# A change to a kernel

A Trainium2 kernel in Tile for eight cores. Each change is traced through the code before it is run; then its result is given, and at the end why.

## The inputs

From the reference program:

~~~python
D_MODEL = 2048
BATCH = 1
SEQ = 256
DEPTH = 1
N_HEADS = 16
HEAD_DIM = 128
D_LIN = N_HEADS * HEAD_DIM
CONV_QKV = 4
CHUNK = 64
POOL_WINDOWS = (2, 4, 8, 16)
N_POOL_GROUPS = len(POOL_WINDOWS)
D_POOL = D_MODEL
POOL_GROUP_DIM = D_POOL // N_POOL_GROUPS
D_FF = 5632
CONV_FFN = 3
EPS = 1e-6
D_IN_PROJ = 4 * D_LIN + 2 * N_HEADS + D_POOL + 2 * D_MODEL
kernel_name = "hybrid_gdn_pool_convglu_trunk"
_drawn_inputs = setup_float32
def setup_float32(seed: int = 0) -> dict:
    key = jax.random.key(0)
    ks = jax.random.split(key, 20)
    f32 = jnp.float32
    def nrm(k, shape, scale):
        return jax.random.normal(k, shape, f32) * scale
    def gain(k, shape):
        return 1.0 + 0.02 * jax.random.normal(k, shape, f32)
    x = jax.random.normal(ks[0], (BATCH, SEQ, D_MODEL), f32)
    a_init = jax.random.uniform(ks[4], (DEPTH, N_HEADS), f32, 1.0, 16.0)
    dt = jnp.exp(jax.random.uniform(ks[5], (DEPTH, N_HEADS), f32, np.log(1e-3), np.log(1e-1)))
    dt_bias = dt + jnp.log(-jnp.expm1(-dt))
    return {
        "x": x,
        "norm_mix_w": gain(ks[1], (DEPTH, D_MODEL)),
        "w_in": nrm(ks[2], (DEPTH, D_MODEL, D_IN_PROJ), D_MODEL ** -0.5),
        "conv_qkv_w": nrm(ks[3], (DEPTH, CONV_QKV, 3 * D_LIN), CONV_QKV ** -0.5),
        "a_log": jnp.log(a_init),
        "dt_bias": dt_bias,
        "gdn_norm_w": gain(ks[6], (DEPTH, HEAD_DIM)),
        "pool_w": nrm(ks[7], (DEPTH, N_POOL_GROUPS, POOL_GROUP_DIM, POOL_GROUP_DIM), POOL_GROUP_DIM ** -0.5),
        "pool_scale": gain(ks[8], (DEPTH, D_POOL)),
        "w_out": nrm(ks[9], (DEPTH, D_MODEL, D_MODEL), D_MODEL ** -0.5),
        "norm_ffn_w": gain(ks[10], (DEPTH, D_MODEL)),
        "w_up": nrm(ks[11], (DEPTH, D_MODEL, 2 * D_FF), D_MODEL ** -0.5),
        "conv_ffn_w": nrm(ks[12], (DEPTH, CONV_FFN, D_FF), CONV_FFN ** -0.5),
        "conv_ffn_b": nrm(ks[13], (DEPTH, D_FF), 0.02),
        "w_down": nrm(ks[14], (DEPTH, D_FF, D_MODEL), D_FF ** -0.5),
        "norm_final_w": gain(ks[15], (D_MODEL,)),
    }
def setup_float32(seed=0):
    import zlib
    import numpy as np
    out = dict(_drawn_inputs(seed))
    spreads = {}
    factors = {'norm_mix_w': 3.73,
     'gdn_norm_w': 26.761,
     'pool_scale': 22.147,
     'norm_ffn_w': 15.191,
     'conv_ffn_b': 21.378,
     'norm_final_w': 7.545}
    for name, (base, spread) in spreads.items():
        noise = np.random.default_rng([zlib.crc32(name.encode()), seed]).standard_normal(out[name].shape)
        drawn = base * np.exp(spread * noise) if base else spread * noise
        out[name] = __import__('jax').numpy.asarray(drawn.astype(out[name].dtype))
    for name, factor in factors.items():
        out[name] = (out[name] * factor).astype(out[name].dtype)
    return out
def setup_inputs():
    return {k: jnp.asarray(v).astype(jnp.bfloat16) for k, v in setup_float32(0).items()}
~~~

## The kernel

This version passes the check below. Parts that the changes do not touch are left out, as marked.

~~~python
import numpy as np
import ml_dtypes
import concourse.bass as bass
from concourse import mybir
AL = mybir.AluOpType
AF = mybir.ActivationFunctionType
BF = mybir.dt.bfloat16
F32 = mybir.dt.float32
I32 = mybir.dt.int32
EPS = 1e-6
G8 = [list(range(8))]
AX8 = ("core_a", "core_b", "hbm")
# ... lines 13 to 32 left out
    triu = (i[:, None] <= i[None, :]).astype(np.float32)
    lev = np.full((128, 128), 99.0, np.float32)
    for li, s in enumerate(NL):
        lev[negmask(s).T != 0] = li
    cb = lev.astype(ml_dtypes.bfloat16)
    pm = np.zeros((8, 128, 386), np.float32)
# ... lines 39 to 48 left out
def kernel(tc, ins, outs):
    nc = tc.nc
    V, S, P, T, SY = nc.vector, nc.scalar, nc.gpsimd, nc.tensor, nc.sync
# ... lines 52 to 62 left out
    ):
        def pj(shape, dt=F32, name="pj"):
            return pp.tile(shape, dt, name=name, tag="pj", bufs=3)
        def ch(shape, dt=F32, name="ch"):
            return pp.tile(shape, dt, name=name, tag="ch", bufs=3)
        def gd(shape, dt=F32, name="gd"):
            return pp.tile(shape, dt, name=name, tag="gd", bufs=2)
        xt = [sb.tile([128, 2048], BF, name=f"xt{b}", tag="b4", bufs=7) for b in range(2)]
        idt = sb.tile([128, 384], BF, name="idt")
        ident, triu, ones = idt[:, 0:128], idt[:, 128:256], idt[:, 256:384]
        triuE = idt[:, 128:384]
        nwr = sb.tile([16, 128], BF, name="nwr")
        rows = sb.tile([5, 128], BF, name="rows")
        adt = sb.tile([128, 4], BF, name="adt")
        cwr = sb.tile([4, 3, 256], BF, name="cwr", tag="rw")
        SY.dma_start(out=idt[:], in_=id_d[:, :])
        S.dma_start(out=nwr[:], in_=ins["norm_mix_w"][0].rearrange("(k p) -> k p", p=128))
# ... lines 80 to 89 left out
        pid_p = P.partition_id()
        pid_v = V.partition_id()
# ... lines 92 to 99 left out
        arE = arena("arE", 8192, "E")
        arK = arena("arK", 3976, "K")
        nmt = arK[:, 3080:3976].rearrange("p (l c) -> p l c", l=7)
# ... lines 103 to 109 left out
        def wseg(t, slot, off, pieces=4):
# ... lines 111 to 113 left out
        wk = wseg(arA, 0, pid * 256 + 2048)
        SY.dma_start(out=cwr[:], in_=ins["conv_qkv_w"][0].rearrange("t (s r) -> t s r", s=3)[:, :, bass.ds(pid * 256, 256)])
        wba = view(arK, 0, 32)
# ... lines 117 to 119 left out
        wpp = wseg(arA, 1, pid * 256 + 8224)
        cb = arK[:, 512:640]
        SY.dma_start(out=cb, in_=cb_d[:, :])
        pmt = arK[:, 640:1026]
        SY.dma_start(out=pmt, in_=pm_d[bass.ds(pid, 1), :, :].rearrange("o p c -> (o p) c"))
        wq = wseg(arA, 2, pid * 256)
        wv = wseg(arB, 0, pid * 256 + 4096)
# ... lines 127 to 129 left out
        plw = view(arK, 1544, 256, 4)
        SY.dma_start(out=plw, in_=ins["pool_w"][0, 0].rearrange("(k p) c -> p k c", p=128))
        wz = wseg(arC, 0, pid * 256 + 6144)
        wga = wseg(arC, 1, pid * 256 + 10272)
        wgb = wseg(arC, 2, pid * 256 + 12320)
        xo = view(arK, 2568, 256, 2)
        fwr = sb.tile([4, 704], BF, name="fwr", tag="rw")
# ... lines 137 to 145 left out
        def load_up():
            t = arena("aru", 12288, "A")
            late["u"] = view(t, 0, 704)
            wload(late["u"], w_up, bass.ds(pid * 704 + 5632, 704), 704, 16)
# ... lines 150 to 164 left out
        lev = cb[:, 0:128]
# ... lines 166 to 169 left out
        onec = sb.tile([128, 1], BF, name="onec")
        V.memset(onec[:], 1.0)
        raw = sb.tile([128, 3, 2, 259], BF, name="raw")
# ... lines 173 to 175 left out
        def rsqrt(src, n, name):
# ... lines 177 to 188 left out
        def rpow(src, n, name):
            y = sb.tile([128, n], F32, name=f"rp_{name}")
            P.tensor_tensor(out=y[:], in0=src, in1=mhalf[:].to_broadcast([128, n]), op=AL.pow)
            return y
        def hilo(src, n, name):
            hl = sb.tile([128, 2, n], BF, name=f"hl_{name}")
            V.tensor_copy(out=hl[:, 0], in_=src)
            V.tensor_tensor(out=hl[:, 1], in0=src, in1=hl[:, 0], op=AL.subtract)
            return hl
        pv = gd([128, 16], BF, name="pv")
        T.transpose(out=pv[:], in_=nwr[:, :], identity=ident[0:16, 0:16])
        nw = sb.tile([128, 16], F32, name="nw")
        V.tensor_copy(out=nw[:], in_=pv[:])
# ... lines 202 to 208 stand in the diff
                bs = slice(b * 128, (b + 1) * 128)
                for g in range(2):
                    pt = (ch if b == 1 and g == 1 else pj)([128, 8, 128], BF, name="pt")
                    for k in range(8):
                        T.transpose(out=pt[:, k, :], in_=xt[b][:, (g * 8 + k) * 128:(g * 8 + k + 1) * 128], identity=ident)
                    if b == 0 or g == 0:
                        V.tensor_tensor(out=hT[:, g * 8:g * 8 + 8, bs], in0=pt[:], in1=nw[:, g * 8:g * 8 + 8].unsqueeze(2).to_broadcast([128, 8, 128]), op=AL.mult)
                    else:
# ... lines 217 to 222 stand in the diff
                T.transpose(out=pc[:, (s * 2 + h) * 4:(s * 2 + h) * 4 + 4], in_=cwr[:, s, h * 128:(h + 1) * 128], identity=ident[0:4, 0:4])
        cwv = sb.tile([128, 24], BF, name="cwv")
        V.tensor_copy(out=cwv[:], in_=pc[:])
        dg = arE[:, 0:3072].rearrange("p (a b) -> p a b", b=128)
        def build_dg(s):
            P.tensor_tensor(
                out=dg[:, s * 8:(s + 1) * 8, :],
                in0=ident.unsqueeze(1).to_broadcast([128, 8, 128]),
# ... lines 231 to 484 stand in the diff
        def half_post(ps, b, name):
            sc = sb.tile([128, 2, 128], BF, name=f"sc_{name}", tag="sc", bufs=2)
            V.tensor_tensor(out=sc[:], in0=ps[:], in1=rB[:, b * 128:(b + 1) * 128].unsqueeze(1).to_broadcast([128, 2, 128]), op=AL.mult)
            th = sb.tile([128, 2, 128], BF, name=f"th_{name}", tag="tg", bufs=2)
            S.activation(out=th[:], in_=sc[:], func=AF.Tanh, scale=0.5)
            return sc, th
        def gate(wt, b, name, between=None):
            ps = pj([128, 2, 128], name=name)
            half_mm(wt, b, ps, 0)
            if between is not None:
                between()
# ... lines 496 to 502 stand in the diff
        def gate_a(b, zz, between=None):
            sc, th = gate(wga, b, "pga", between)
            g0 = sb.tile([128, 2, 128], BF, name="g0", bufs=1)
            V.scalar_tensor_tensor(out=g0[:], in0=th[:], scalar=1.0, in1=zz[:], op0=AL.add, op1=AL.mult)
            g1 = sb.tile([128, 2, 128], BF, name=f"g1{b}")
            V.tensor_scalar(out=g1[:], in0=g0[:], scalar1=gw[:], scalar2=None, op0=AL.mult)
            return g1
        def gate_b(b):
            sc, th = gate(wgb, b, "pgb")
            ybg = sb.tile([128, 2, 128], BF, name=f"ybg{b}")
            V.scalar_tensor_tensor(out=ybg[:], in0=th[:], scalar=1.0, in1=yb[:, :, b * 128:(b + 1) * 128], op0=AL.add, op1=AL.mult)
            return ybg
        mixT, xall, rstB, resid, r8 = ([None] * 2 for _ in range(5))
        def onorm(b):
            sso = sb.tile([128, 2], F32, name=f"sso{b}")
            junk = sb.tile([128, 128], BF, name="junk", bufs=2)
            for h in range(2):
                S.activation(out=junk[:], in_=po[b][:, h, :], func=AF.Square, accum_out=sso[:, h:h + 1])
            fo = sb.tile([128, 2], F32, name=f"fo{b}")
            V.scalar_tensor_tensor(out=fo[:], in0=sso[:], scalar=1.0 / 128, in1=epsq[:, b, :], op0=AL.mult, op1=AL.add)
            fr = rpow(fo[:], 2, f"o{b}")
            on = sb.tile([128, 2, 128], BF, name="on", bufs=1)
            for h in range(2):
                S.activation(out=on[:, h, :], in_=po[b][:, h, :], func=AF.Copy, scale=fr[:, h:h + 1])
            return on
        def mix(b, on, g1, ybg):
            pt = gd([128, 2, 128], BF, name="pto")
            for h in range(2):
                T.transpose(out=pt[:, h, :], in_=on[:, h, :], identity=ident)
            m0 = sb.tile([128, 2, 128], BF, name="m0", bufs=1)
            V.tensor_tensor(out=m0[:], in0=pt[:], in1=g1[:], op=AL.mult)
# ... lines 534 to 539 stand in the diff
                inc = cc.remote_dma_broadcast_einops(dst[:], src[:], remote_sem=rv, repeat="R p f -> S p R f")
# ... lines 541 to 550 stand in the diff
        def wout(b):
            x1w[b] = sb.tile([128, 256], BF, name=f"x1w{b}")
            sqx[b] = sb.tile([128, 2, 128], BF, name="sqx", bufs=1)
            x1T[b] = sb.tile([128, 2, 128], BF, name="x1T", bufs=1)
            for o in range(2):
                ps = (pj, ch)[o]([128, 128], name=f"pwo{o}")
                T.matmul(ps[:], lhsT=xo[:, b, o * 128:(o + 1) * 128], rhs=ident, start=True, stop=False)
                for kt in range(16):
                    T.matmul(ps[:], lhsT=wo[:, kt, o * 128:(o + 1) * 128], rhs=mixT[b][:, kt // 2, (kt % 2) * 128:(kt % 2) * 128 + 128], start=False, stop=kt == 15)
                V.tensor_scalar(out=x1w[b][:, o * 128:(o + 1) * 128], in0=ps[:], scalar1=vec[:, o:o + 1], scalar2=None, op0=AL.mult)
                S.activation(out=sqx[b][:, o, :], in_=ps[:], func=AF.Square)
                V.tensor_copy(out=x1T[b][:, o, :], in_=ps[:])
# ... lines 563 to 574 left out
        class Coll:
            def __init__(self, dsts):
                self.cm = tc.collective(replica_groups=G8, shared_outs=[d[:] for d in dsts], sems=len(dsts))
# ... lines 578 to 580 left out
            def send(self, dst, src, pat="R p f -> S p R f"):
                n = self.idx[id(dst)]
                self.inc[n] = self.cc.remote_dma_broadcast_einops(dst[:], src, remote_sem=self.cc.sems[n], repeat=pat)
            def wait(self, dst):
                n = self.idx[id(dst)]
                self.cc.wait_inc(self.cc.sems[n], self.inc[n], acquire=[dst[:]])
            def close(self):
                self.cm.__exit__(None, None, None)
        def rms_col(b):
            pq = gd([128, 1], name="pq")
            T.matmul(pq[:], lhsT=r8[b][:], rhs=onef[:], start=True, stop=True)
            ms = sb.tile([128, 1], F32, name=f"msf{b}")
# ... lines 593 to 612 left out
        def ffn_tile(b, i, mid=None):
            pg = pj([128, 128], name="pgt")
# ... lines 615 to 619 left out
            pu = ch([128, 128], name="put")
# ... lines 621 to 623 left out
        def gate_post(b, i, pq, fill=None):
            pg, pu = pq
# ... lines 626 to 641 left out
        def up_post(q):
            b, i, pu, ge = q
# ... lines 644 to 725 left out
        with tc.manual_schedule(engines={mybir.EngineType.PE, mybir.EngineType.Pool, mybir.EngineType.DVE}):
# ... lines 727 to 866 left out
~~~

## The check

Each version is built for the chip and then run in the instruction-level simulator with its race detector on. The run must end, and the outputs must be finite and agree with the reference within bounds. A version can fail by a data race, a semaphore race, a deadlock, NaN or inf, wrong values, a read of memory that it has not written, or a refusal by the build. The simulator fills memory that was never written with NaN and refuses most reads of bytes that still belong to an earlier tile. Tile gives a tile its slot at its first write; tiles of one tag take their slots in the order in which the code first writes them, while other ready work may be reordered; a deadlock over slots is found when the kernel is built.

## Change 1, to the kernel above

~~~diff
--- before.py
+++ after.py
@@ -202,7 +202,7 @@
         hT = sb.tile([128, 16, 256], BF, name="hT")
         ss0 = sb.tile([128, 2], F32, name="ss0")
         jx = sb.tile([128, 2048], BF, name="jx", tag="b4", bufs=7)
-        with tc.manual_schedule(engines={mybir.EngineType.Activation}):
+        with tc.manual_schedule(engines={mybir.EngineType.Activation, mybir.EngineType.DVE}):
             for b in range(2):
                 if b == 0:
                     S.activation(out=jx[:], in_=xt[b][:], func=AF.Square, accum_out=ss0[:, b:b + 1])
@@ -217,6 +217,8 @@
                         for k in range(8):
                             S.activation(out=hT[:, 8 + k, bs], in_=pt[:, k, :], func=AF.Copy, scale=nw[:, 8 + k:9 + k])
             S.activation(out=jx[:], in_=xt[1][:], func=AF.Square, accum_out=ss0[:, 1:2])
+            for b in range(2):
+                V.tensor_copy(out=xo[:, b, :], in_=xt[b][:, bass.ds(pid_v * 256, 256)])
         pc = gd([128, 24], BF, name="pc")
         for s in range(3):
             for h in range(2):
@@ -231,254 +233,29 @@
                 in1=cwv[:, s * 8:(s + 1) * 8].unsqueeze(2).to_broadcast([128, 8, 128]),
                 op=AL.mult,
             )
-        build_dg(1)
-        ms = sb.tile([128, 2], F32, name="ms0")
-        V.tensor_scalar(out=ms[:], in0=ss0[:], scalar1=1.0 / 2048, scalar2=EPS, op0=AL.mult, op1=AL.add)
-        rstd = rsqrt(ms[:], 2, "x")
+        yqk = arE[:, 3072:4096].rearrange("p (s h t) -> p s h t", s=2, h=2)
+        sq = sb.tile([128, 2, 2, 256], BF, name="sq", tag="c2", bufs=2)
+        sse = sb.tile([128, 2, 2, 2], F32, name="sse")
+        LT = sb.tile([128, 2, 384], BF, name="LT")
+        PT = sb.tile([128, 2, 384], BF, name="PT")
+        U, X = [None, None], [None, None]
+        epsq = sb.tile([128, 2, 2], F32, name="epsq")
+        yb = sb.tile([128, 2, 256], BF, name="yb", tag="u1")
+        hold = {}
+        po = [None, None]
+        with tc.manual_schedule(engines={mybir.EngineType.Pool}):
+            ms = sb.tile([128, 2], F32, name="ms0")
+            V.tensor_scalar(out=ms[:], in0=ss0[:], scalar1=1.0 / 2048, scalar2=EPS, op0=AL.mult, op1=AL.add)
+            wsel = sb.tile([128, 16, 4], BF, name="wsel")
+            for k in range(2):
+                P.tensor_copy(out=wsel[:, :, 2 * k:2 * k + 2], in_=wba[:, :, bass.ds(pid_p * 2 + 16 * k, 2)])
+            rstd = rpow(ms[:], 2, "x")
+            build_dg(1)
+            build_dg(0)
+            build_dg(2)
         rhl = hilo(rstd[:], 2, "x")
         rB = sb.tile([128, 256], F32, name="rB")
-        prb = gd([128, 256], name="prb")
-        for b in range(2):
-            for i in range(2):
-                T.matmul(prb[:, b * 128:(b + 1) * 128], lhsT=rhl[:, i, b:b + 1].to_broadcast([128, 128]), rhs=ident, start=i == 0, stop=i == 1)
-        V.tensor_copy(out=rB[:], in_=prb[:])
         rB2 = rB[:].unsqueeze(1).to_broadcast([128, 2, 256])
-        wsel = sb.tile([128, 16, 4], BF, name="wsel")
-        for k in range(2):
-            P.tensor_copy(out=wsel[:, :, 2 * k:2 * k + 2], in_=wba[:, :, bass.ds(pid_p * 2 + 16 * k, 2)])
-        build_dg(0)
-        build_dg(2)
-        def proj_pair(wt, name):
-            ps = pj([128, 2, 256], name=name)
-            for o in range(2):
-                for kt in range(16):
-                    T.matmul(ps[:, o, :], lhsT=wt[:, kt, o * 128:(o + 1) * 128], rhs=hT[:, kt, :], start=kt == 0, stop=kt == 15)
-            return ps
-        def proj_stream(wt, name):
-            ps = [[(pj if b == 0 else ch)([128, 128], name=f"{name}{o}{b}") for b in range(2)] for o in range(2)]
-            for g in range(2):
-                for b in range(2):
-                    for kt in range(g * 8, g * 8 + 8):
-                        for o in range(2):
-                            T.matmul(ps[o][b][:], lhsT=wt[:, kt, o * 128:(o + 1) * 128], rhs=hT[:, kt, b * 128:(b + 1) * 128], start=kt == 0, stop=kt == 15)
-            return ps
-        yqk = arE[:, 3072:4096].rearrange("p (s h t) -> p s h t", s=2, h=2)
-        sq = sb.tile([128, 2, 2, 256], BF, name="sq", tag="c2", bufs=2)
-        pss = [None, None]
-        sse = sb.tile([128, 2, 2, 2], F32, name="sse")
-        def qk_branch(s, wt):
-            if s == 1:
-                ps = proj_stream(wt, f"pp{s}")
-                for o in range(2):
-                    for b in range(2):
-                        bs = slice(b * 128, (b + 1) * 128)
-                        V.tensor_tensor(out=raw[:, s, o, 3 + b * 128:131 + b * 128], in0=ps[o][b][:], in1=rB[:, bs], op=AL.mult)
-            else:
-                ps = proj_pair(wt, f"pp{s}")
-                V.tensor_tensor(out=raw[:, s, :, 3:259], in0=ps[:], in1=rB2, op=AL.mult)
-            pcv = pj([128, 2, 256], name="pcv")
-            for h in range(2):
-                for j in range(4):
-                    T.matmul(pcv[:, h, :], lhsT=dg[:, (s * 2 + h) * 4 + j, :], rhs=raw[:, s, h, j:j + 256], start=j == 0, stop=j == 3)
-            th = sb.tile([128, 2, 256], F32, name="th", tag="f2", bufs=2)
-            S.activation(out=th[:], in_=pcv[:], func=AF.Tanh, scale=0.5)
-            V.scalar_tensor_tensor(out=yqk[:, s], in0=th[:], scalar=1.0, in1=pcv[:], op0=AL.add, op1=AL.mult)
-            S.activation(out=sq[:, s], in_=yqk[:, s], func=AF.Square)
-            pss = gd([128, 2, 2], name="pss")
-            for b in range(2):
-                for h in range(2):
-                    T.matmul(pss[:, b, h:h + 1], lhsT=sq[:, s, h, b * 128:(b + 1) * 128], rhs=onec[:], start=True, stop=True)
-            V.tensor_scalar(out=sse[:, s], in0=pss[:], scalar1=4 * EPS, scalar2=None, op0=AL.add)
-        pba = gd([128, 2, 4], name="pba")
-        for b in range(2):
-            for kt in range(16):
-                T.matmul(pba[:, b, :], lhsT=hT[:, kt, b * 128:(b + 1) * 128], rhs=wsel[:, kt, :], start=kt == 0, stop=kt == 15)
-        ba = sb.tile([128, 2, 4], F32, name="ba")
-        V.tensor_tensor(out=ba[:], in0=pba[:], in1=rstd[:].unsqueeze(2).to_broadcast([128, 2, 4]), op=AL.mult)
-        adf = sb.tile([128, 4], F32, name="adf")
-        V.tensor_copy(out=adf[:], in_=adt[:])
-        nea = sb.tile([128, 2], F32, name="nea")
-        S.activation(out=nea[:], in_=adf[:, 0:2], func=AF.Exp)
-        xa = sb.tile([128, 2, 2], F32, name="xa")
-        V.tensor_tensor(out=xa[:], in0=ba[:, :, 2:4], in1=adf[:, 2:4].unsqueeze(1).to_broadcast([128, 2, 2]), op=AL.add)
-        nab = sb.tile([128, 2, 2], F32, name="nab")
-        V.scalar_tensor_tensor(out=nab[:], in0=xa[:], scalar=-1.0, in1=xa[:], op0=AL.mult, op1=AL.min)
-        ex = sb.tile([128, 2, 2], F32, name="ex")
-        S.activation(out=ex[:], in_=nab[:], func=AF.Exp)
-        ln = sb.tile([128, 2, 2], F32, name="ln")
-        S.activation(out=ln[:], in_=ex[:], func=AF.Ln, bias=1.0)
-        sp = sb.tile([128, 2, 2], F32, name="sp")
-        V.scalar_tensor_tensor(out=sp[:], in0=xa[:], scalar=0.0, in1=ln[:], op0=AL.max, op1=AL.add)
-        gg = sb.tile([128, 2, 2], F32, name="gg")
-        V.scalar_tensor_tensor(out=gg[:], in0=sp[:], scalar=-1.0, in1=nea[:].unsqueeze(1).to_broadcast([128, 2, 2]), op0=AL.mult, op1=AL.mult)
-        tb0 = sb.tile([128, 2, 2], F32, name="tb0")
-        tbi = sb.tile([128, 2, 2], F32, name="tbi")
-        V.scalar_tensor_tensor(out=tbi[:], in0=ln[:], scalar=0.0, in1=ba[:, :, 0:2], op0=AL.mult, op1=AL.add)
-        S.activation(out=tb0[:], in_=tbi[:], func=AF.Tanh, scale=0.5)
-        beta = sb.tile([128, 2, 2], F32, name="beta")
-        V.tensor_scalar(out=beta[:], in0=tb0[:], scalar1=0.5, scalar2=0.5, op0=AL.mult, op1=AL.add)
-        ghl = hilo(gg[:].rearrange("p b h -> p (b h)"), 4, "g")
-        pgc = gd([128, 2, 2], name="pgc")
-        pgg = gd([128, 2, 256], name="pgg")
-        for i in range(2):
-            T.matmul(pgc[:, 0, :], lhsT=triu, rhs=ghl[:, i, 0:2], start=i == 0, stop=i == 1)
-        for i in range(2):
-            T.matmul(pgc[:, 1, :], lhsT=ones, rhs=ghl[:, i, 0:2], start=i == 0, stop=False)
-            T.matmul(pgc[:, 1, :], lhsT=triu, rhs=ghl[:, i, 2:4], start=False, stop=i == 1)
-        for h in range(2):
-            for i in range(2):
-                T.matmul(pgg[:, h, :], lhsT=ghl[:, i, h:h + 1].to_broadcast([128, 128]), rhs=triuE, start=i == 0, stop=False)
-                T.matmul(pgg[:, h, 128:256], lhsT=ghl[:, i, 2 + h:3 + h].to_broadcast([128, 128]), rhs=triu, start=False, stop=i == 1)
-        for li in range(7):
-            V.tensor_scalar(out=nmt[:, li, :], in0=lev, scalar1=float(li), scalar2=-1.0, op0=AL.is_equal, op1=AL.mult)
-        gcol = sb.tile([128, 2, 2], F32, name="gcol")
-        V.tensor_copy(out=gcol[:], in_=pgc[:])
-        qk_branch(1, wk)
-        DT = sb.tile([128, 2, 384], BF, name="DT")
-        for h in range(2):
-            E = sb.tile([128, 384], F32, name="E", tag="f2", bufs=2)
-            if h == 0:
-                V.tensor_scalar(out=E[:, 0:256], in0=pgg[:, h, :], scalar1=gcol[:, 0, h:h + 1], scalar2=0.0, op0=AL.subtract, op1=AL.min)
-                V.tensor_scalar(out=E[:, 256:384], in0=pgg[:, h, 128:256], scalar1=gcol[:, 1, h:h + 1], scalar2=0.0, op0=AL.subtract, op1=AL.min)
-            else:
-                S.activation(out=E[:, 0:256], in_=pgg[:, h, :], func=AF.Relu, scale=-1.0, bias=gcol[:, 0, h:h + 1])
-                S.activation(out=E[:, 256:384], in_=pgg[:, h, 128:256], func=AF.Relu, scale=-1.0, bias=gcol[:, 1, h:h + 1])
-            S.activation(out=DT[:, h, :], in_=E[:], func=AF.Exp, scale=1.0 if h == 0 else -1.0)
-        cc_ = sb.tile([128, 2, 2], F32, name="cc_")
-        V.reciprocal(out=cc_[:], in_=sse[:, 1])
-        cj = sb.tile([128, 2, 2], F32, name="cj")
-        V.tensor_tensor(out=cj[:], in0=cc_[:], in1=beta[:], op=AL.mult)
-        LT = sb.tile([128, 2, 384], BF, name="LT")
-        PT = sb.tile([128, 2, 384], BF, name="PT")
-        def gram(s, dst):
-            for h in range(2):
-                pg = gd([128, 384], name="pg")
-                T.matmul(pg[:, 0:256], lhsT=yqk[:, 1, h, 0:128], rhs=yqk[:, s, h, :], start=True, stop=True)
-                T.matmul(pg[:, 256:384], lhsT=yqk[:, 1, h, 128:256], rhs=yqk[:, s, h, 128:256], start=True, stop=True)
-                V.scalar_tensor_tensor(out=dst[:, h, 0:256], in0=pg[:, 0:256], scalar=cj[:, 0, h:h + 1], in1=DT[:, h, 0:256], op0=AL.mult, op1=AL.mult)
-                V.scalar_tensor_tensor(out=dst[:, h, 256:384], in0=pg[:, 256:384], scalar=cj[:, 1, h:h + 1], in1=DT[:, h, 256:384], op0=AL.mult, op1=AL.mult)
-        gram(1, LT)
-        def diag(m):
-            return LT[:].rearrange("p h (b t) -> p h b t", t=128)[:, :, 0:3:2, :]
-        for b in range(2):
-            V.tensor_copy(out=xo[:, b, :], in_=xt[b][:, bass.ds(pid_v * 256, 256)])
-        LS = []
-        for li in range(7):
-            t = arE[:, 4096 + 512 * li:4608 + 512 * li].rearrange("p (h b t) -> p h b t", h=2, b=2)
-            (V if li < 4 else P).tensor_tensor(out=t, in0=diag(LT), in1=nmt[:, li, :].unsqueeze(1).unsqueeze(1).to_broadcast([128, 2, 2, 128]), op=AL.mult)
-            LS.append(t)
-        rsk = rpow(sse[:, 1].rearrange("p b h -> p (b h)"), 4, "k")
-        rtk = sb.tile([128, 4], F32, name="rtk")
-        V.tensor_tensor(out=rtk[:], in0=rsk[:], in1=sse[:, 1].rearrange("p b h -> p (b h)"), op=AL.mult)
-        U, X = [None, None], [None, None]
-        for b in range(2):
-            XU = sb.tile([128, 2, 2, 128], BF, name=f"XU{b}", bufs=2)
-            pl = ch([128, 2, 128], BF, name="pl")
-            for h in range(2):
-                T.transpose(out=pl[:, h, :], in_=LS[0][:, h, b, :], identity=ident)
-            V.tensor_tensor(out=XU[:, 0], in0=pl[:], in1=ident.unsqueeze(1).to_broadcast([128, 2, 128]), op=AL.add)
-            V.tensor_tensor(out=XU[:, 1], in0=LS[0][:, :, b, :], in1=ident.unsqueeze(1).to_broadcast([128, 2, 128]), op=AL.add)
-            X[b], U[b] = XU[:, 0], XU[:, 1]
-        for li in range(1, 7):
-            last = li == 6
-            for b in range(2):
-                p1 = ch([128, 2, 128], name="p1")
-                for h in range(2):
-                    T.matmul(p1[:, h, :], lhsT=LS[li][:, h, b, :], rhs=X[b][:, h, :], start=True, stop=True)
-                W = sb.tile([128, 2, 128], BF, name=f"W{b}", bufs=2)
-                V.tensor_tensor(out=W[:], in0=p1[:], in1=ident.unsqueeze(1).to_broadcast([128, 2, 128]), op=AL.add)
-                p2 = ch([128, 2, 2, 128], name="p2")
-                XU = sb.tile([128, 2, 2, 128], BF, name=f"XU{b}", bufs=2)
-                if not last:
-                    for h in range(2):
-                        T.matmul(p2[:, 0, h, :], lhsT=U[b][:, h, :], rhs=W[:, h, :], start=True, stop=True)
-                    S.copy(out=XU[:, 0], in_=p2[:, 0])
-                for h in range(2):
-                    T.matmul(p2[:, 1, h, :], lhsT=W[:, h, :], rhs=U[b][:, h, :], start=True, stop=True)
-                if b == 0:
-                    V.tensor_copy(out=XU[:, 1], in_=p2[:, 1])
-                else:
-                    S.copy(out=XU[:, 1], in_=p2[:, 1])
-                X[b], U[b] = XU[:, 0], XU[:, 1]
-        u = sb.tile([128, 2, 256], BF, name="u", tag="u1")
-        ps = [pj([128, 256], name=f"pu{b}") for b in range(2)]
-        for kt in range(16):
-            for b in range(2):
-                T.matmul(ps[b][:], lhsT=hT[:, kt, b * 128:(b + 1) * 128], rhs=wpp[:, kt, :], start=kt == 0, stop=kt == 15)
-        for b in range(2):
-            S.activation(out=u[:, b, :], in_=ps[b][:], func=AF.Copy, scale=rstd[:, b:b + 1])
-        pld = sb.tile([128, 512], BF, name="pld")
-        ps = pj([128, 2, 256], name="pm")
-        for m in range(2):
-            T.matmul(ps[:, m, :], lhsT=u[:, 0, m * 128:(m + 1) * 128], rhs=pmt[:, 0:256], start=True, stop=False)
-            T.matmul(ps[:, m, 128:256], lhsT=u[:, 1, m * 128:(m + 1) * 128], rhs=pmt[:, 256:384], start=False, stop=True)
-        S.copy(out=pld[:], in_=ps[:].rearrange("p m t -> p (m t)"))
-        pall = [sb.tile([128, 8, 256], BF, name=f"pall{m}", tag="b4", bufs=7) for m in range(2)]
-        with tc.collective(replica_groups=G8, shared_outs=[pall[0][:], pall[1][:]], sems=1) as cc:
-            (rv,) = cc.sems
-            inc = 0
-            for m in range(2):
-                inc += cc.remote_dma_broadcast_einops(pall[m][:], pld[:, m * 256:(m + 1) * 256], remote_sem=rv, repeat="R p f -> S p R f")
-            cc.wait_inc(rv, inc, acquire=[pall[0][:], pall[1][:]])
-        qk_branch(0, wq)
-        epsq = sb.tile([128, 2, 2], F32, name="epsq")
-        V.tensor_scalar(out=epsq[:], in0=sse[:, 0], scalar1=128 * EPS, scalar2=None, op0=AL.mult)
-        ps = proj_pair(wv, "pp2")
-        V.tensor_tensor(out=raw[:, 2, :, 3:259], in0=ps[:], in1=rB2, op=AL.mult)
-        pcv = pj([128, 2, 256], name="pcv")
-        for b in range(2):
-            for h in range(2):
-                for j in range(4):
-                    T.matmul(pcv[:, b, h * 128:(h + 1) * 128], lhsT=raw[:, 2, h, b * 128 + j:b * 128 + j + 128], rhs=dg[:, (4 + h) * 4 + j, :], start=j == 0, stop=j == 3)
-        th = sb.tile([128, 2, 256], F32, name="th", tag="f2", bufs=2)
-        S.activation(out=th[:], in_=pcv[:], func=AF.Tanh, scale=0.5)
-        yv = sb.tile([128, 2, 256], BF, name="yv")
-        V.scalar_tensor_tensor(out=yv[:], in0=th[:], scalar=1.0, in1=pcv[:], op0=AL.add, op1=AL.mult)
-        vh = sb.tile([128, 2, 2, 128], BF, name="vh")
-        for b in range(2):
-            for h in range(2):
-                V.tensor_scalar(out=vh[:, b, h, :], in0=yv[:, b, h * 128:(h + 1) * 128], scalar1=rtk[:, 2 * b + h:2 * b + h + 1], scalar2=0.5, op0=AL.mult, op1=AL.mult)
-        gram(0, PT)
-        for b in range(2):
-            sl = PT[:, :, 256 * b:256 * b + 128]
-            P.affine_select(out=sl, in_=sl, pattern=[[0, 2], [1, 128]], compare_op=AL.is_ge, fill=0.0, base=0, channel_multiplier=-1)
-        load_up()
-        po = [None, None]
-        pw = ch([128, 2, 128], name="pw")
-        for h in range(2):
-            T.matmul(pw[:, h, :], lhsT=U[0][:, h, :], rhs=vh[:, 0, h, :], start=True, stop=True)
-        w1 = sb.tile([128, 2, 128], BF, name="w1")
-        S.copy(out=w1[:], in_=pw[:])
-        po[0] = gd([128, 2, 128], name="po0")
-        for h in range(2):
-            T.matmul(po[0][:, h, :], lhsT=PT[:, h, 0:128], rhs=w1[:, h, :], start=True, stop=True)
-        pv2 = gd([128, 6], BF, name="pv2")
-        T.transpose(out=pv2[:, 0:5], in_=rows[:, :], identity=ident[0:5, 0:5])
-        vec = sb.tile([128, 5], F32, name="vec")
-        V.tensor_copy(out=vec[:], in_=pv2[:, 0:5])
-        hps = sb.tile([128, 2], F32, name="hps")
-        V.tensor_scalar(out=hps[:], in0=vec[:, 2:4], scalar1=0.5, scalar2=None, op0=AL.mult)
-        gw = sb.tile([128, 1], F32, name="gw")
-        V.tensor_scalar(out=gw[:], in0=vec[:, 4:5], scalar1=0.25, scalar2=None, op0=AL.mult)
-        pf = gd([128, 6, 4], BF, name="pf")
-        for i in range(6):
-            m = 128 if i < 5 else 64
-            T.transpose(out=pf[0:m, i, :], in_=fwr[:, i * 128:i * 128 + m], identity=ident[0:4, 0:4])
-        fv = sb.tile([128, 6, 4], F32, name="fv")
-        V.tensor_copy(out=fv[:, 0:5, :], in_=pf[:, 0:5, :])
-        V.tensor_copy(out=fv[0:64, 5, :], in_=pf[0:64, 5, :])
-        mk = sb.tile([128, 1], F32, name="mk")
-        V.tensor_copy(out=mk[:], in_=pmt[:, 384:385])
-        yb = sb.tile([128, 2, 256], BF, name="yb", tag="u1")
-        psel = sb.tile([128, 2, 2, 256], BF, name="psel", tag="c2", bufs=2)
-        for m in range(2):
-            V.tensor_copy(out=psel[:, m], in_=pall[m][:, bass.ds((pid_v // 2) * 2, 2), :])
-        ps = pj([128, 2, 256], name="py")
-        for o in range(2):
-            for m in range(4):
-                T.matmul(ps[:, o, :], lhsT=plw[:, m, o * 128:(o + 1) * 128], rhs=psel[:, m % 2, m // 2, :], start=m == 0, stop=m == 3)
-        for o in range(2):
-            S.activation(out=yb[:, o, :], in_=ps[:, o, :], func=AF.Copy, scale=hps[:, o:o + 1])
         def half_mm(wt, b, ps, o):
             for kt in range(16):
                 T.matmul(ps[:, o, :], lhsT=wt[:, kt, o * 128:(o + 1) * 128], rhs=hT[:, kt, b * 128:(b + 1) * 128], start=kt == 0, stop=kt == 15)
@@ -496,7 +273,10 @@
             half_mm(wt, b, ps, 1)
             return half_post(ps, b, name)
         def gate_z(b, between=None):
-            sc, th = gate(wz, b, "pz", between)
+            return z_gate(*gate(wz, b, "pz", between))
+        def z_post(ps, b):
+            return z_gate(*half_post(ps, b, "pz"))
+        def z_gate(sc, th):
             zz = sb.tile([128, 2, 128], BF, name="zz", bufs=1)
             V.scalar_tensor_tensor(out=zz[:], in0=th[:], scalar=1.0, in1=sc[:], op0=AL.add, op1=AL.mult)
             return zz
@@ -534,6 +314,291 @@
             mx = sb.tile([128, 256], BF, name=f"mx{b}")
             V.tensor_tensor(out=mx[:].rearrange("p (h t) -> p h t", h=2), in0=m0[:], in1=ybg[:], op=AL.add)
             return mx
+        def conv_post(s, h, pcv):
+            th = sb.tile([128, 256], F32, name="th", tag="f2", bufs=2)
+            S.activation(out=th[:], in_=pcv[:, h, :], func=AF.Tanh, scale=0.5)
+            V.scalar_tensor_tensor(out=yqk[:, s, h, :], in0=th[:], scalar=1.0, in1=pcv[:, h, :], op0=AL.add, op1=AL.mult)
+            S.activation(out=sq[:, s, h, :], in_=yqk[:, s, h, :], func=AF.Square)
+        def conv_mm(s, h, j, pcv):
+            T.matmul(pcv[:, h, :], lhsT=dg[:, (s * 2 + h) * 4 + j, :], rhs=raw[:, s, h, j:j + 256], start=j == 0, stop=j == 3)
+        def norms(s):
+            pss = gd([128, 2, 2], name="pss")
+            for b in range(2):
+                for h in range(2):
+                    T.matmul(pss[:, b, h:h + 1], lhsT=sq[:, s, h, b * 128:(b + 1) * 128], rhs=onec[:], start=True, stop=True)
+            V.tensor_scalar(out=sse[:, s], in0=pss[:], scalar1=4 * EPS, scalar2=None, op0=AL.add)
+        def gram_mm(s, h):
+            pg = gd([128, 384], name="pg")
+            T.matmul(pg[:, 0:256], lhsT=yqk[:, 1, h, 0:128], rhs=yqk[:, s, h, :], start=True, stop=True)
+            T.matmul(pg[:, 256:384], lhsT=yqk[:, 1, h, 128:256], rhs=yqk[:, s, h, 128:256], start=True, stop=True)
+            return pg
+        def gram_post(h, pg, dst, cj, DT):
+            V.scalar_tensor_tensor(out=dst[:, h, 0:256], in0=pg[:, 0:256], scalar=cj[:, 0, h:h + 1], in1=DT[:, h, 0:256], op0=AL.mult, op1=AL.mult)
+            V.scalar_tensor_tensor(out=dst[:, h, 256:384], in0=pg[:, 256:384], scalar=cj[:, 1, h:h + 1], in1=DT[:, h, 256:384], op0=AL.mult, op1=AL.mult)
+        def stream():
+            ps = [pj([128, 256], name=f"pu{b}") for b in range(2)]
+            for kt in range(16):
+                for b in range(2):
+                    T.matmul(ps[b][:], lhsT=hT[:, kt, b * 128:(b + 1) * 128], rhs=wpp[:, kt, :], start=kt == 0, stop=kt == 15)
+                    yield
+            u = sb.tile([128, 2, 256], BF, name="u", tag="u1")
+            for b in range(2):
+                S.activation(out=u[:, b, :], in_=ps[b][:], func=AF.Copy, scale=rstd[:, b:b + 1])
+            def proj(ps, wt, o):
+                for kt in range(16):
+                    T.matmul(ps[:, o, :], lhsT=wt[:, kt, o * 128:(o + 1) * 128], rhs=hT[:, kt, :], start=kt == 0, stop=kt == 15)
+                    yield
+            pq = pj([128, 2, 256], name="pp0")
+            yield from proj(pq, wq, 0)
+            pld = sb.tile([128, 512], BF, name="pld")
+            pm = pj([128, 2, 256], name="pm")
+            for m in range(2):
+                T.matmul(pm[:, m, :], lhsT=u[:, 0, m * 128:(m + 1) * 128], rhs=pmt[:, 0:256], start=True, stop=False)
+                yield
+                T.matmul(pm[:, m, 128:256], lhsT=u[:, 1, m * 128:(m + 1) * 128], rhs=pmt[:, 256:384], start=False, stop=True)
+                yield
+            S.copy(out=pld[:], in_=pm[:].rearrange("p m t -> p (m t)"))
+            pall = [sb.tile([128, 8, 256], BF, name=f"pall{m}", tag="b4", bufs=7) for m in range(2)]
+            with tc.collective(replica_groups=G8, shared_outs=[pall[0][:], pall[1][:]], sems=1) as cc:
+                (rv,) = cc.sems
+                inc = 0
+                for m in range(2):
+                    inc += cc.remote_dma_broadcast_einops(pall[m][:], pld[:, m * 256:(m + 1) * 256], remote_sem=rv, repeat="R p f -> S p R f")
+                cc.wait_inc(rv, inc, acquire=[pall[0][:], pall[1][:]])
+            yield from proj(pq, wq, 1)
+            load_up()
+            V.tensor_tensor(out=raw[:, 0, :, 3:259], in0=pq[:], in1=rB2, op=AL.mult)
+            pv_ = pj([128, 2, 256], name="pp2")
+            yield from proj(pv_, wv, 0)
+            pcv = pj([128, 2, 256], name="pcv")
+            for h in range(2):
+                for j in range(4):
+                    conv_mm(0, h, j, pcv)
+                    yield
+                conv_post(0, h, pcv)
+            yield from proj(pv_, wv, 1)
+            V.tensor_tensor(out=raw[:, 2, :, 3:259], in0=pv_[:], in1=rB2, op=AL.mult)
+            norms(0)
+            V.tensor_scalar(out=epsq[:], in0=sse[:, 0], scalar1=128 * EPS, scalar2=None, op0=AL.mult)
+            for h in range(2):
+                pg = gram_mm(0, h)
+                gram_post(h, pg, PT, hold["cj"], hold["DT"])
+                yield
+                yield
+            for b in range(2):
+                sl = PT[:, :, 256 * b:256 * b + 128]
+                P.affine_select(out=sl, in_=sl, pattern=[[0, 2], [1, 128]], compare_op=AL.is_ge, fill=0.0, base=0, channel_multiplier=-1)
+            pz = pj([128, 2, 128], name="pz")
+            half_mm(wz, 0, pz, 0)
+            for _ in range(8):
+                yield
+            pcv = pj([128, 2, 256], name="pcv")
+            for b in range(2):
+                for h in range(2):
+                    for j in range(4):
+                        T.matmul(pcv[:, b, h * 128:(h + 1) * 128], lhsT=raw[:, 2, h, b * 128 + j:b * 128 + j + 128], rhs=dg[:, (4 + h) * 4 + j, :], start=j == 0, stop=j == 3)
+                    yield
+                    yield
+            th = sb.tile([128, 2, 256], F32, name="th", tag="f2", bufs=2)
+            S.activation(out=th[:], in_=pcv[:], func=AF.Tanh, scale=0.5)
+            yv = sb.tile([128, 2, 256], BF, name="yv")
+            V.scalar_tensor_tensor(out=yv[:], in0=th[:], scalar=1.0, in1=pcv[:], op0=AL.add, op1=AL.mult)
+            hold["yv"] = yv
+            half_mm(wz, 0, pz, 1)
+            hold["zz"] = z_post(pz, 0)
+            for _ in range(8):
+                yield
+            psel = sb.tile([128, 2, 2, 256], BF, name="psel", tag="c2", bufs=2)
+            for m in range(2):
+                V.tensor_copy(out=psel[:, m], in_=pall[m][:, bass.ds((pid_v // 2) * 2, 2), :])
+            py = pj([128, 2, 256], name="py")
+            for o in range(2):
+                for m in range(4):
+                    T.matmul(py[:, o, :], lhsT=plw[:, m, o * 128:(o + 1) * 128], rhs=psel[:, m % 2, m // 2, :], start=m == 0, stop=m == 3)
+                    yield
+            hold["py"] = py
+        st_ = stream()
+        def fill(n):
+            for _ in range(n):
+                if next(st_, 0) == 0:
+                    break
+        with tc.manual_schedule(engines={mybir.EngineType.PE}):
+            ps = [[(pj if b == 0 else ch)([128, 128], name=f"pp1{o}{b}") for b in range(2)] for o in range(2)]
+            def k_mm(g, b):
+                for kt in range(g * 8, g * 8 + 8):
+                    for o in range(2):
+                        T.matmul(ps[o][b][:], lhsT=wk[:, kt, o * 128:(o + 1) * 128], rhs=hT[:, kt, b * 128:(b + 1) * 128], start=kt == 0, stop=kt == 15)
+            k_mm(0, 0)
+            k_mm(1, 0)
+            k_mm(0, 1)
+            k_mm(1, 1)
+            prb = gd([128, 256], name="prb")
+            for b in range(2):
+                for i in range(2):
+                    T.matmul(prb[:, b * 128:(b + 1) * 128], lhsT=rhl[:, i, b:b + 1].to_broadcast([128, 128]), rhs=ident, start=i == 0, stop=i == 1)
+            V.tensor_copy(out=rB[:], in_=prb[:])
+            for o in range(2):
+                for b in range(2):
+                    bs = slice(b * 128, (b + 1) * 128)
+                    V.tensor_tensor(out=raw[:, 1, o, 3 + b * 128:131 + b * 128], in0=ps[o][b][:], in1=rB[:, bs], op=AL.mult)
+            pba = gd([128, 2, 4], name="pba")
+            for b in range(2):
+                for kt in range(16):
+                    T.matmul(pba[:, b, :], lhsT=hT[:, kt, b * 128:(b + 1) * 128], rhs=wsel[:, kt, :], start=kt == 0, stop=kt == 15)
+            ba = sb.tile([128, 2, 4], F32, name="ba")
+            V.tensor_tensor(out=ba[:], in0=pba[:], in1=rstd[:].unsqueeze(2).to_broadcast([128, 2, 4]), op=AL.mult)
+            adf = sb.tile([128, 4], F32, name="adf")
+            V.tensor_copy(out=adf[:], in_=adt[:])
+            nea = sb.tile([128, 2], F32, name="nea")
+            S.activation(out=nea[:], in_=adf[:, 0:2], func=AF.Exp)
+            xa = sb.tile([128, 2, 2], F32, name="xa")
+            V.tensor_tensor(out=xa[:], in0=ba[:, :, 2:4], in1=adf[:, 2:4].unsqueeze(1).to_broadcast([128, 2, 2]), op=AL.add)
+            nab = sb.tile([128, 2, 2], F32, name="nab")
+            V.scalar_tensor_tensor(out=nab[:], in0=xa[:], scalar=-1.0, in1=xa[:], op0=AL.mult, op1=AL.min)
+            ex = sb.tile([128, 2, 2], F32, name="ex")
+            S.activation(out=ex[:], in_=nab[:], func=AF.Exp)
+            ln = sb.tile([128, 2, 2], F32, name="ln")
+            S.activation(out=ln[:], in_=ex[:], func=AF.Ln, bias=1.0)
+            sp = sb.tile([128, 2, 2], F32, name="sp")
+            V.scalar_tensor_tensor(out=sp[:], in0=xa[:], scalar=0.0, in1=ln[:], op0=AL.max, op1=AL.add)
+            gg = sb.tile([128, 2, 2], F32, name="gg")
+            V.scalar_tensor_tensor(out=gg[:], in0=sp[:], scalar=-1.0, in1=nea[:].unsqueeze(1).to_broadcast([128, 2, 2]), op0=AL.mult, op1=AL.mult)
+            tb0 = sb.tile([128, 2, 2], F32, name="tb0")
+            tbi = sb.tile([128, 2, 2], F32, name="tbi")
+            V.scalar_tensor_tensor(out=tbi[:], in0=ln[:], scalar=0.0, in1=ba[:, :, 0:2], op0=AL.mult, op1=AL.add)
+            S.activation(out=tb0[:], in_=tbi[:], func=AF.Tanh, scale=0.5)
+            beta = sb.tile([128, 2, 2], F32, name="beta")
+            V.tensor_scalar(out=beta[:], in0=tb0[:], scalar1=0.5, scalar2=0.5, op0=AL.mult, op1=AL.add)
+            ghl = hilo(gg[:].rearrange("p b h -> p (b h)"), 4, "g")
+            pcv = pj([128, 2, 256], name="pcv")
+            fill(4)
+            for h in range(2):
+                for j in range(4):
+                    conv_mm(1, h, j, pcv)
+                conv_post(1, h, pcv)
+            fill(2)
+            pgc = gd([128, 2, 2], name="pgc")
+            pgg = gd([128, 2, 256], name="pgg")
+            for i in range(2):
+                T.matmul(pgc[:, 0, :], lhsT=triu, rhs=ghl[:, i, 0:2], start=i == 0, stop=i == 1)
+            for i in range(2):
+                T.matmul(pgc[:, 1, :], lhsT=ones, rhs=ghl[:, i, 0:2], start=i == 0, stop=False)
+                T.matmul(pgc[:, 1, :], lhsT=triu, rhs=ghl[:, i, 2:4], start=False, stop=i == 1)
+            for h in range(2):
+                for i in range(2):
+                    T.matmul(pgg[:, h, :], lhsT=ghl[:, i, h:h + 1].to_broadcast([128, 128]), rhs=triuE, start=i == 0, stop=False)
+                    T.matmul(pgg[:, h, 128:256], lhsT=ghl[:, i, 2 + h:3 + h].to_broadcast([128, 128]), rhs=triu, start=False, stop=i == 1)
+            gcol = sb.tile([128, 2, 2], F32, name="gcol")
+            V.tensor_copy(out=gcol[:], in_=pgc[:])
+            DT = sb.tile([128, 2, 384], BF, name="DT")
+            for h in range(2):
+                E = sb.tile([128, 384], F32, name="E", tag="f2", bufs=2)
+                if h == 0:
+                    V.tensor_scalar(out=E[:, 0:256], in0=pgg[:, h, :], scalar1=gcol[:, 0, h:h + 1], scalar2=0.0, op0=AL.subtract, op1=AL.min)
+                    V.tensor_scalar(out=E[:, 256:384], in0=pgg[:, h, 128:256], scalar1=gcol[:, 1, h:h + 1], scalar2=0.0, op0=AL.subtract, op1=AL.min)
+                else:
+                    S.activation(out=E[:, 0:256], in_=pgg[:, h, :], func=AF.Relu, scale=-1.0, bias=gcol[:, 0, h:h + 1])
+                    S.activation(out=E[:, 256:384], in_=pgg[:, h, 128:256], func=AF.Relu, scale=-1.0, bias=gcol[:, 1, h:h + 1])
+                S.activation(out=DT[:, h, :], in_=E[:], func=AF.Exp, scale=1.0 if h == 0 else -1.0)
+            hold["DT"] = DT
+            fill(6)
+            pgs = [gram_mm(1, h) for h in range(2)]
+            norms(1)
+            cc_ = sb.tile([128, 2, 2], F32, name="cc_")
+            V.reciprocal(out=cc_[:], in_=sse[:, 1])
+            cj = sb.tile([128, 2, 2], F32, name="cj")
+            V.tensor_tensor(out=cj[:], in0=cc_[:], in1=beta[:], op=AL.mult)
+            hold["cj"] = cj
+            for li in range(7):
+                V.tensor_scalar(out=nmt[:, li, :], in0=lev, scalar1=float(li), scalar2=-1.0, op0=AL.is_equal, op1=AL.mult)
+            for h in range(2):
+                gram_post(h, pgs[h], LT, cj, DT)
+            diag = LT[:].rearrange("p h (b t) -> p h b t", t=128)[:, :, 0:3:2, :]
+            LS = []
+            for li in range(7):
+                t = arE[:, 4096 + 512 * li:4608 + 512 * li].rearrange("p (h b t) -> p h b t", h=2, b=2)
+                (V if li < 4 else P).tensor_tensor(out=t, in0=diag, in1=nmt[:, li, :].unsqueeze(1).unsqueeze(1).to_broadcast([128, 2, 2, 128]), op=AL.mult)
+                LS.append(t)
+            rsk = rpow(sse[:, 1].rearrange("p b h -> p (b h)"), 4, "k")
+            rtk = sb.tile([128, 4], F32, name="rtk")
+            V.tensor_tensor(out=rtk[:], in0=rsk[:], in1=sse[:, 1].rearrange("p b h -> p (b h)"), op=AL.mult)
+            fill(22)
+            pls = []
+            for b in range(2):
+                pl = ch([128, 2, 128], BF, name="pl")
+                for h in range(2):
+                    T.transpose(out=pl[:, h, :], in_=LS[0][:, h, b, :], identity=ident)
+                pls.append(pl)
+            for b in range(2):
+                XU = sb.tile([128, 2, 2, 128], BF, name=f"XU{b}", bufs=2)
+                V.tensor_tensor(out=XU[:, 0], in0=pls[b][:], in1=ident.unsqueeze(1).to_broadcast([128, 2, 128]), op=AL.add)
+                V.tensor_tensor(out=XU[:, 1], in0=LS[0][:, :, b, :], in1=ident.unsqueeze(1).to_broadcast([128, 2, 128]), op=AL.add)
+                X[b], U[b] = XU[:, 0], XU[:, 1]
+            fill(5)
+            for li in range(1, 7):
+                last = li == 6
+                W = []
+                for b in range(2):
+                    p1 = ch([128, 2, 128], name="p1")
+                    for h in range(2):
+                        T.matmul(p1[:, h, :], lhsT=LS[li][:, h, b, :], rhs=X[b][:, h, :], start=True, stop=True)
+                    w = sb.tile([128, 2, 128], BF, name=f"W{b}", bufs=2)
+                    V.tensor_tensor(out=w[:], in0=p1[:], in1=ident.unsqueeze(1).to_broadcast([128, 2, 128]), op=AL.add)
+                    W.append(w)
+                fill(4)
+                for b in range(2):
+                    p2 = ch([128, 2, 2, 128], name="p2")
+                    XU = sb.tile([128, 2, 2, 128], BF, name=f"XU{b}", bufs=2)
+                    if not last:
+                        for h in range(2):
+                            T.matmul(p2[:, 0, h, :], lhsT=U[b][:, h, :], rhs=W[b][:, h, :], start=True, stop=True)
+                        S.copy(out=XU[:, 0], in_=p2[:, 0])
+                    for h in range(2):
+                        T.matmul(p2[:, 1, h, :], lhsT=W[b][:, h, :], rhs=U[b][:, h, :], start=True, stop=True)
+                    if b == 0:
+                        V.tensor_copy(out=XU[:, 1], in_=p2[:, 1])
+                    else:
+                        S.copy(out=XU[:, 1], in_=p2[:, 1])
+                    X[b], U[b] = XU[:, 0], XU[:, 1]
+                fill(3)
+            fill(1000)
+            vh = sb.tile([128, 2, 2, 128], BF, name="vh")
+            for b in range(2):
+                for h in range(2):
+                    V.tensor_scalar(out=vh[:, b, h, :], in0=hold["yv"][:, b, h * 128:(h + 1) * 128], scalar1=rtk[:, 2 * b + h:2 * b + h + 1], scalar2=0.5, op0=AL.mult, op1=AL.mult)
+            pv2 = gd([128, 6], BF, name="pv2")
+            T.transpose(out=pv2[:, 0:5], in_=rows[:, :], identity=ident[0:5, 0:5])
+            vec = sb.tile([128, 5], F32, name="vec")
+            V.tensor_copy(out=vec[:], in_=pv2[:, 0:5])
+            hps = sb.tile([128, 2], F32, name="hps")
+            V.tensor_scalar(out=hps[:], in0=vec[:, 2:4], scalar1=0.5, scalar2=None, op0=AL.mult)
+            gw = sb.tile([128, 1], F32, name="gw")
+            V.tensor_scalar(out=gw[:], in0=vec[:, 4:5], scalar1=0.25, scalar2=None, op0=AL.mult)
+            pf = gd([128, 6, 4], BF, name="pf")
+            for i in range(6):
+                m = 128 if i < 5 else 64
+                T.transpose(out=pf[0:m, i, :], in_=fwr[:, i * 128:i * 128 + m], identity=ident[0:4, 0:4])
+            fv = sb.tile([128, 6, 4], F32, name="fv")
+            V.tensor_copy(out=fv[:, 0:5, :], in_=pf[:, 0:5, :])
+            V.tensor_copy(out=fv[0:64, 5, :], in_=pf[0:64, 5, :])
+            mk = sb.tile([128, 1], F32, name="mk")
+            V.tensor_copy(out=mk[:], in_=pmt[:, 384:385])
+            zz = hold["zz"]
+            for o in range(2):
+                S.activation(out=yb[:, o, :], in_=hold["py"][:, o, :], func=AF.Copy, scale=hps[:, o:o + 1])
+            pw = ch([128, 2, 128], name="pw")
+            for h in range(2):
+                T.matmul(pw[:, h, :], lhsT=U[0][:, h, :], rhs=vh[:, 0, h, :], start=True, stop=True)
+            w1 = sb.tile([128, 2, 128], BF, name="w1")
+            S.copy(out=w1[:], in_=pw[:])
+            def first_po():
+                po[0] = gd([128, 2, 128], name="po0")
+                for h in range(2):
+                    T.matmul(po[0][:, h, :], lhsT=PT[:, h, 0:128], rhs=w1[:, h, :], start=True, stop=True)
+            g1 = gate_a(0, zz, first_po)
+            on = onorm(0)
+            ybg = gate_b(0)
+            mx = mix(0, on, g1, ybg)
         def allgather(dst, src):
             with tc.collective(replica_groups=G8, shared_outs=[dst[:]], sems=1) as cc:
                 (rv,) = cc.sems
@@ -541,10 +606,6 @@
                 cc.wait_inc(rv, inc, acquire=[dst[:]])
         def arena4(name):
             return sb.tile([128, 8, 256], BF, name=name, tag="b4", bufs=7)
-        on = onorm(0)
-        g1 = gate_a(0, gate_z(0))
-        ybg = gate_b(0)
-        mx = mix(0, on, g1, ybg)
         mixT[0] = arena4("mixT0")
         allgather(mixT[0], mx)
         x1w, x1k, rr, sqx, x1T, rs = ([None] * 2 for _ in range(6))
~~~

### Trace

1. The hunks, in diff order.
   - Hunk 1: `manual_schedule` around the input transposes also takes the DVE queue.
   - Hunk 2: the two `xo` copies move into that block.
   - Hunk 3, the large one: removes `qk_branch`, `gram`, the pool path and so on from here. It declares `yqk`, `sq`, `sse`, `LT`, `PT`, `epsq`, `yb` early. The Pool queue gets a fixed order of `wsel`, `rpow` for `rstd`, and three `build_dg` calls.
   - Hunk 4: `gate_z` is split into `z_post` and `z_gate`.
   - Hunk 5: adds `conv_post`, `norms`, `gram_mm`, `gram_post`, the generator `stream()`, `fill`, and a PE `manual_schedule` block that interleaves them. Tags: `pj` (3 slots), `ch` (3), `gd` (2), and SBUF tags `f2`, `c2`, `u1`, `b4`.
   - Hunk 6: removes the old `onorm`/`gate_a`/`gate_b`/`mix` calls for block 0, now inside the PE block.

2. Hunks 1 and 2. `V.tensor_copy(out=xo[:, b, :], in_=xt[b][:, bass.ds(pid_v * 256, 256)])` reads `xt`, loaded by DMA, through an offset that the removed copy also used. `xo` is at 2568, with 2×256 columns up to 3080, where `nmt` begins, so the two do not overlap. The `hT` multiplies precede the copies on DVE and depend only on PE transposes and `nw`. No earlier DVE instruction needs `xo`, so this closes.

3. Hunk 3, Pool queue. `rpow` needs `ms`, which DVE makes from `ss0`; `build_dg` needs `cwv`, which DVE copies from `pc`. Could the fixed order loop back? `wsel` reads `wba` from a DMA, and nothing upstream of `ms` or `cwv` needs a Pool result among the printed lines. `AL.pow` on Pool with SBUF operands already served `rsk`. No cycle here.

4. `pj` slots. First writes follow code order: `pp100` and `pp110` in `k_mm`; then `fill(4)` starts the stream, whose `pu0` and `pu1` are written first; then `pcv` at `conv_mm(1, 0, 0, pcv)`. Although `pcv = pj(...)` precedes `fill(4)`, its slot comes at its first matmul. So `pu0` takes the third slot, while `pu1` and `pcv` need `pp100` and `pp110` released. Those are released by the four `raw[:, 1, ...]` multiplies, which need only `rB` from `prb`, itself before them on PE. Satisfiable.

5. Names used by the stream before they exist? `hold["cj"]` is read at its second gram. Trips before `cj` is set: 4 + 2 + 6 = 12 yields, all within the 32 yields of `pu0`/`pu1`. The block after that, `fill(22)`, brings the total to 34, which is two into `proj(pq, wq, 0)`. So `hold["cj"]` and `hold["DT"]` are set long before use. `hold["yv"]`, `hold["zz"]` and `hold["py"]` are set before `fill(1000)` returns. Closed.

6. `gd` slots, the tag with the fewest: `return pp.tile(shape, dt, name=name, tag="gd", bufs=2)`. First writes in order, among the printed lines: `pv`, `pc`, `prb`, `pba`, `pgc`, `pgg`, then those of `pgs = [gram_mm(1, h) for h in range(2)]`, then `norms(1)`.
   - `prb` is freed by the copy to `rB`, and `pba` by the multiply into `ba`.
   - `pgc` and `pgg` occupy both slots; `gcol`'s copy frees the first, and the `E` instructions free the second. Neither needs a later `gd` tile.
   - `gram_mm(1, 0)` makes `pg` number 0 in one slot, `gram_mm(1, 1)` makes `pg` number 1 in the other. Both slots are now held.
   - `norms(1)` does `pss = gd([128, 2, 2], name="pss")` and its first write is `T.matmul(pss[:, b, h:h + 1], ...)`. This is a third live tile.

7. Does either `pg` get released before `pss` needs its slot? The only readers are in `gram_post(h, pgs[h], LT, cj, DT)`, reading `pg[:, 0:256]` with `scalar=cj[:, 0, h:h + 1]`. Follow `cj`: `V.tensor_tensor(out=cj[:], in0=cc_[:], in1=beta[:], ...)`; `cc_` is `V.reciprocal(out=cc_[:], in_=sse[:, 1])`; `sse[:, 1]` is written only by `V.tensor_scalar(out=sse[:, s], in0=pss[:], ...)` in `norms(1)`. So `pg` 0 waits on `cj`, on `sse[:, 1]`, on `pss`, on a `gd` slot, on `pg` 0 or 1. `pg` 1 waits on the same `cj`.

8. Could anything break this circle? Might `pss` be written first by reordering? Tiles of one tag are first written in code order, and PE is under `manual_schedule`, so the `pss` matmuls stay behind the gram matmuls. Might another `sse[:, 1]` source exist? `norms(0)` writes `sse[:, 0]`, later in the stream. Might the small `pss` share a bank with a `pg`? Each tile takes its own slot, and two live tiles of a tag cannot hold one. The removed code ran the `pss` matmul inside `qk_branch(1, wk)` and formed `cj` before `gram(1, LT)`, with each `pg` consumed right after its matmul, so it never held two unread `pg` tiles ahead of `pss`. The circle stands on every schedule.

9. The stream's own grams, for comparison: `norms(0)` comes first, then each `pg = gram_mm(0, h)` is followed by `gram_post`, with `hold["cj"]` already computed. No such loop there by itself.

10. `ch` slots: `pls` takes two at once, then two `p1` tiles, each freed by its `W` add; then two `p2`, freed by the copies into `XU`. At most two are live and unread, of three. PSUM in all is 3 + 3 + 2 = 8 banks, as the Trainium skill's PSUM page gives for the memory, so no spare bank exists either.

11. SBUF tags: `u` and `yb` share `u1`, but `yb` is first written after `u` has been read by the `pm` matmuls. `sq` and `psel` share `c2` with 2 slots. `f2` takes two `th` for the keys, then two `E`, each read by ScalarE, and later ones follow. No circle seen.

12. Weighing: the remaining new accesses appear ordered by tile dependencies, and no illegal operand shows in the printed lines. The `gd` circle in steps 6 to 8 needs no particular timing and is met while slots are being assigned, before any run. The forecast is a deadlock over the `gd` slots found at the build: two key-gram tiles hold both slots while `pss`, which their readers need through `cj`, waits for one.

Verdict before the run: it deadlocks (chance of passing: 3 in 100).

### Result

The version deadlocked.

~~~text
concourse.bass_interp.DeadlockException: Deadlock detected!
Tile pss_534 (needed by I-535, InstMatmult from kernel.py::328) is waiting for a slot of tag 'gd' of pool 'ps' (bufs=2); all of that tag's slots are held by pg_528, pg_531.
Tile aru_763 (needed by I-764, InstDMACopy from kernel.py::106) is waiting for a slot of tag 'A' of pool 'wt' (bufs=1); all of that tag's slots are held by arA_158.
If the tiles on a line above must be live at the same time, raise bufs= for their tag or give some of them another tag.
Core 0, ins I-536, InstMatmult from kernel.py::328 deadlocked waiting for instruction I-535, InstMatmult from kernel.py::328 to start in instruction I-536
Core 0, ins I-537, InstMatmult from kernel.py::328 deadlocked waiting for instruction I-535, InstMatmult from kernel.py::328 to start in instruction I-537
Core 0, ins I-539, InstTensorScalarPtr from kernel.py::329 deadlocked waiting for instruction I-536, InstMatmult from kernel.py::328 to complete in instruction I-539
Core 0, ins I-539, InstTensorScalarPtr from kernel.py::329 deadlocked waiting for instruction I-538, InstMatmult from kernel.py::328 to complete in instruction I-539
Core 0, ins I-539, InstTensorScalarPtr from kernel.py::329 deadlocked waiting for instruction I-537, InstMatmult from /opt
~~~

## Trying a fix

Steps 6 to 8 found this. `pss_534` is the tile of `norms(1)`; `pg_528` and `pg_531` are the two key-gram tiles holding tag 'gd'. The `aru_763` line is a consequence: `load_up()` waits for `arA_158`, whose stream reads of `wpp` and `wq` stand behind the stuck matmul.

~~~diff
--- before.py
+++ after.py
@@ -503,6 +503,6 @@
             hold["DT"] = DT
             fill(6)
+            norms(1)
             pgs = [gram_mm(1, h) for h in range(2)]
-            norms(1)
             cc_ = sb.tile([128, 2, 2], F32, name="cc_")
             V.reciprocal(out=cc_[:], in_=sse[:, 1])
~~~

`pss` now takes the slot of `pgc`, freed by the `gcol` copy, and is freed by the write of `sse[:, 1]`; the two `pg` tiles follow, and neither stands before their `cj`. The stream is 12 yields in, so it holds no `gd` tile. Its own `norms(0)` already precedes its grams. Recounted `pj` and `ch` orders close, and `aru` needs only reads placed before `load_up()`. No tile is added; a race or stall in left-out lines remains possible. Chance of passing: 83 in 100.

The patched version passed the check.

The run confirms that no slot cycle is left and bears out that the 'A' line was a consequence. It does not isolate the `ch` and `pj` counts, and the patched version was not run on a chip. The patch cures the fault. It gives up running the key-gram matmuls ahead of the `pss` matmuls, so they now also follow the wait for `sq`. Calling `norms(1)` between the two `gram_mm(1, h)` calls would keep one ahead. In the cause, "stream reads of `wpp` and `wq` stand behind the stuck matmul" is false for 12 of the 32 `wpp` reads: `fill(4)`, `fill(2)` and `fill(6)` place those ahead. The words "neither stands before their `cj`" are false as written: both `gram_mm(1, h)` calls still stand above the line that makes `cj`. That is harmless, because `cj` now waits for no `gd` tile later than the two `pg` tiles.

## Why change 1 failed

The rule that decides the case comes from the check's description: a tile gets its slot at its first write, and tiles of one tag are first written in code order. A tile whose readers' operands depend on a later tile of the tag must therefore leave that tile a slot. Before the change, `qk_branch(1, wk)` and the forming of `cj` stood ahead of `gram(1, LT)`, which read each `pg` right after its matmuls.

On a chip. The build stops while the instructions are being ordered, so no program exists and nothing reaches a chip.

The trace in hindsight. The trace reached the real cause, and steps 6 to 8 decided it.

Step 4 is false where it says `pp100` and `pp110` are "released by the four `raw[:, 1, ...]` multiplies": only the two with b = 0 read those tiles; the other two read `ch` tiles. Its conclusion stands. Step 5 is loose where it says that `hold["cj"]` is read at the second gram: the stream passes it to `gram_post` at both of its grams, so the first use is at h = 0. That is still long after `cj` is set. Step 10 counts too few with "At most two are live and unread": the next level's first `p1` needs only the copy of `p2[:, 0]` for b = 0, so nothing printed keeps it from being written while both `p2` tiles still have a reader to come. That makes three, which the three `ch` slots still hold.

Step 1's tag list omits 'A', the tag of the message's second line; `load_up()` now runs inside the stream. The patched version leaves that unchanged and passes.

Step 3 relied on `rpow`, which reads `mhalf`, whose definition is left out. The passing result bears out steps 10 and 11 in that the patched version has no slot cycle.

To carry over. When a change hoists several PSUM matmuls ahead of the work that makes their readers' operands, count the tiles of that tag live at once against its bufs, and check whether any operand of a reader depends on a later tile of the same tag.
